# A change to a kernel

A Trainium2 kernel in raw Bass. Each change is traced through the code before it is run; then its result is given, and at the end why.

## The inputs

From the reference program:

~~~python
D_MODEL = 1024
BATCH = 1
SEQ = 256
DEPTH = 2
RMS_EPS = 1e-6
L2_EPS = 1e-6
NEG_INF = -1e30
DN_HEADS = 4
DN_HEAD_DIM = 128
DN_WIDTH = DN_HEADS * DN_HEAD_DIM
DN_CONV = 4
DN_CHUNK = 64
SC_GROUPS = 4
SC_WIDTH = SC_GROUPS * 128
SC_CONV = 3
SWA_Q_HEADS = 16
SWA_KV_HEADS = 2
SWA_HEAD_DIM = 64
SWA_WINDOW = 128
SWA_BLOCK = 128
FFN_DIM = 3584
N_EXPERTS = 8
TOP_K = 2
EXPERT_DIM = 3584
EVEN_IN_SIZES = (DN_WIDTH, DN_WIDTH, DN_WIDTH,
                 DN_WIDTH,
                 DN_HEADS, DN_HEADS,
                 SC_WIDTH, SC_WIDTH, SC_WIDTH)
EVEN_IN = sum(EVEN_IN_SIZES)
EVEN_MIX = DN_WIDTH + SC_WIDTH
ODD_IN_SIZES = (SWA_Q_HEADS * SWA_HEAD_DIM, SWA_KV_HEADS * SWA_HEAD_DIM, SWA_KV_HEADS * SWA_HEAD_DIM)
ODD_IN = sum(ODD_IN_SIZES)
ODD_MIX = SWA_Q_HEADS * SWA_HEAD_DIM
kernel_name = "hybrid_deltanet_shortconv_swa_moe"
_drawn_inputs = setup_inputs
def setup_inputs(seed: int = 0) -> dict:
    key = jax.random.key(seed)
    ks = iter(jax.random.split(key, 32))
    f32 = jnp.float32
    ne = (DEPTH + 1) // 2
    no = DEPTH // 2
    def dense(shape, fan_in):
        return jax.random.normal(next(ks), shape, f32) * (fan_in ** -0.5)
    def gain(shape):
        return 1.0 + 0.05 * jax.random.normal(next(ks), shape, f32)
    x = jax.random.normal(next(ks), (BATCH, SEQ, D_MODEL), f32)
    a_init = jax.random.uniform(next(ks), (ne, DN_HEADS), f32, 1.0, 16.0)
    dt = jnp.exp(jax.random.uniform(next(ks), (ne, DN_HEADS), f32,
                                    float(np.log(1e-3)), float(np.log(1e-1))))
    return {
        "x": x,
        "ev_norm1": gain((ne, D_MODEL)),
        "ev_w_in": dense((ne, D_MODEL, EVEN_IN), D_MODEL),
        "ev_conv_qkv": dense((ne, DN_CONV, 3 * DN_WIDTH), DN_CONV),
        "ev_a_log": jnp.log(a_init),
        "ev_dt_bias": dt + jnp.log(-jnp.expm1(-dt)),
        "ev_o_norm": gain((ne, DN_HEAD_DIM)),
        "ev_conv_sc": dense((ne, SC_CONV, SC_WIDTH), SC_CONV),
        "ev_w_out": dense((ne, EVEN_MIX, D_MODEL), EVEN_MIX),
        "ev_norm2": gain((ne, D_MODEL)),
        "ev_ffn_w1": dense((ne, D_MODEL, FFN_DIM), D_MODEL),
        "ev_ffn_w3": dense((ne, D_MODEL, FFN_DIM), D_MODEL),
        "ev_ffn_w2": dense((ne, FFN_DIM, D_MODEL), FFN_DIM),
        "od_norm1": gain((no, D_MODEL)),
        "od_w_in": dense((no, D_MODEL, ODD_IN), D_MODEL),
        "od_q_norm": gain((no, SWA_HEAD_DIM)),
        "od_k_norm": gain((no, SWA_HEAD_DIM)),
        "od_sinks": 0.5 * jax.random.normal(next(ks), (no, SWA_Q_HEADS), f32),
        "od_w_out": dense((no, ODD_MIX, D_MODEL), ODD_MIX),
        "od_norm2": gain((no, D_MODEL)),
        "od_router": dense((no, D_MODEL, N_EXPERTS), D_MODEL),
        "od_moe_w1": dense((no, N_EXPERTS, D_MODEL, EXPERT_DIM), D_MODEL),
        "od_moe_w3": dense((no, N_EXPERTS, D_MODEL, EXPERT_DIM), D_MODEL),
        "od_moe_w2": dense((no, N_EXPERTS, EXPERT_DIM, D_MODEL), EXPERT_DIM),
    }
def setup_inputs(seed=0):
    import zlib
    import numpy as np
    out = dict(_drawn_inputs(seed))
    spreads = {}
    factors = {'od_q_norm': 2.837, 'od_k_norm': 2.747, 'od_sinks': 16.594}
    for name, (base, spread) in spreads.items():
        noise = np.random.default_rng([zlib.crc32(name.encode()), seed]).standard_normal(out[name].shape)
        drawn = base * np.exp(spread * noise) if base else spread * noise
        out[name] = __import__('jax').numpy.asarray(drawn.astype(out[name].dtype))
    for name, factor in factors.items():
        out[name] = (out[name] * factor).astype(out[name].dtype)
    return out
~~~

## The kernel

This version passes the check below. Parts that the changes do not touch are left out, as marked.

~~~python
from contextlib import ExitStack
import numpy as np
import concourse.bass as bass
from concourse import mybir
F32 = mybir.dt.float32
F32R = mybir.dt.float32r
I32 = mybir.dt.int32
U32 = mybir.dt.uint32
ALU = mybir.AluOpType
ACT = mybir.ActivationFunctionType
AX = mybir.AxisListType
P = 128
D = 1024
T = 256
TT = T // P
KD = D // P
H = 4
GW = 512
F = 3584
# ... lines 20 to 22 left out
CAP = 3 * P // 4
# ... lines 24 to 26 left out
UNIT = KD * GW
HALF = UNIT // 2
NS = 3
# ... lines 30 to 36 left out
U_ROUTER = U_OUT1 + 2
U_MOE = U_ROUTER + 1
NB = 8
SB = 2
SBW = F // SB
STRIPS = 4
SW = P // STRIPS
SG = CAP // SW
SN = SBW // STRIPS
YN = D // STRIPS
SC = SBW // P
# ... lines 48 to 50 left out
RAW_USES = U_MOE // NS
EVEN_COL = {U_Q: 0, U_K: 512, U_V: 1024, U_Z: 1536, U_BG: 2056, U_CG: 2568, U_XIN: 3080}
C_ID, C_UI, C_US, C_ONE, C_IOTA, C_TOK, C_MAIN = 0, 128, 256, 384, 512, 640, 642
# ... lines 54 to 76 left out
def build_program(nc, a, out):
    with ExitStack() as ctx:
        def sb(name, shape, dt=F32):
            return ctx.enter_context(nc.sbuf_tensor(name, shape, dt))
        def sem(names):
            return [ctx.enter_context(nc.semaphore(n)) for n in names.split()]
        raw = [sb(f"raw{s}", [P, UNIT]) for s in range(NS)]
        whi, wlo, wide = [], [], []
# ... lines 85 to 89 left out
        hThi = sb("hThi", [P, KD, T], F32R)
        hTlo = sb("hTlo", [P, KD, T], F32R)
# ... lines 92 to 101 left out
        ident, upper, strict, ones, iota = (cst[:, c:c + P] for c in (C_ID, C_UI, C_US, C_ONE, C_IOTA))
# ... lines 103 to 110 left out
        def ar(at, *shape):
            return view(arena, at, *shape)
# ... lines 113 to 118 left out
        xn = ar(0, TT, D)
# ... lines 120 to 159 left out
        xg, ys = ar(0, D), ar(D, D)
        xghi, xglo = hThi[:, :, 0:CAP], hTlo[:, :, 0:CAP]
        ss, rs = sm(0, TT), sm(2, TT)
# ... lines 163 to 175 left out
        ps = [ctx.enter_context(nc.psum_tensor(f"ps{n}", [P, GW], F32)) for n in range(8)]
# ... lines 177 to 179 left out
        def by_slot(t):
            return t[:, 0:4 * CAP].rearrange("p (c i) -> p c i", i=CAP)
        def pairs(t):
            return t[:, :].rearrange("p (k t) -> p k t", k=2)
        raw_full = sem("raw_full0 raw_full1 raw_full2")
        hi_ready, lo_ready, unit_used = sem("hi_ready lo_ready unit_used")
# ... lines 186 to 190 left out
        rs_ready, gains_in = sem("rs_ready gains_in")
# ... lines 192 to 213 left out
        def split_hi(act, u, s, n, size=UNIT, halves=(0, 1)):
# ... lines 215 to 217 left out
            for h in halves:
                part = slice(h * size // 2, (h + 1) * size // 2)
                act.copy(whi[s][:, part], raw[s][:, part]).then_inc(hi_ready, 1)
        def split_lo(dve, u, s, size=UNIT, halves=(0, 1)):
            for h in halves:
                part = slice(h * size // 2, (h + 1) * size // 2)
# ... lines 224 to 230 left out
        def product(pe, to, lhi, llo, rhi, rlo, first, last):
            pe.matmul(to, lhi, rhi, start=first, stop=False)
            pe.matmul(to, lhi, rlo, start=False, stop=False)
            return pe.matmul(to, llo, rhi, start=False, stop=last)
        def tokens_by_columns(pe, u, to, tile, n=GW, s=None, left=None, fresh=None):
# ... lines 236 to 311 left out
        def column_block(w, c0, n=GW):
# ... lines 313 to 326 left out
        def first_loads(sp, u0, w1, w3, order=(0, 1, 2)):
# ... lines 328 to 339 left out
        def act_silu(act, tiles, u, g):
# ... lines 341 to 344 left out
            for t in range(tiles):
                act.activation(sil[rows, t, :], H1[t][rows, :], ACT.Silu,
                               scale=1.0 if tiles == 1 else rs[:, t:t + 1]).then_inc(sil_ready, 1)
        def act_aT(act, g, at=0):
# ... lines 349 to 359 left out
        def dve_aT(dve, g, at=0):
# ... lines 361 to 365 left out
        def pe_turn(pe, g, at=0):
# ... lines 367 to 370 left out
        def down(pe, to, s, half, first, last, at=0):
# ... lines 372 to 387 left out
        PROJ = [ps[4:6], ps[6:8], ps[0:2]]
# ... lines 389 to 393 left out
        BANKS = [0, 1, 0, 1, 0, 1, 2]
        PAIR = [slice(0, 2), slice(2, 4)]
        NAT = [4, 5, 2, 3]
# ... lines 397 to 414 left out
        def even_scalar(act):
# ... lines 416 to 431 left out
            def take(n, dst):
                act.wait_ge(unit_used, n + 1)
                for b in range(2):
                    act.copy(dst[:, PAIR[b], :], pairs(PROJ[BANKS[n]][b])).then_inc(proj_taken, 1)
# ... lines 436 to 441 left out
            for n in range(3):
                take(n, conv_in[n][:, :, 3:3 + T])
                act.wait_ge(proj_taken, 2 * n + 2)
                for c in range(H):
                    act.activation((Q, K, V)[n][:, c, :], conv_in[n][:, c, 0:T], ACT.Copy,
                                   scale=convw[:, H * n + c, 0:1]).then_inc(tap_ready, 1)
# ... lines 448 to 468 left out
            for b in range(2):
                act.wait_ge((z_half, unit_used)[b], (1, 7)[b])
                act.activation(zs[:, PAIR[b], :], pairs(PROJ[2][b]), ACT.Silu).then_inc(proj_taken, 1)
            for t, b in BLOCKS:
                act.wait_ge(tri_init, 2 * t + b + 1)
                act.copy(TB[t][:, 0, PAIR[b]], pair_of(ps[4 + 2 * t + b])).then_inc(T_ready, 1)
            for n in range(1, LEVELS):
                for t, b in BLOCKS:
                    act.wait_ge(m1_ps, 4 * (n - 1) + 2 * t + b + 1)
                    act.copy(M1[t][:, PAIR[b]], pair_of(ps[2 * t + b])).then_inc(m1_ready, 1)
                if n in (1, 2):
                    half = PAIR[n - 1]
                    act.copy(hThi[:, 4:8][:, half], ysc[:, half]).then_inc(mix_hi, 1)
            low, high = HALVES
            for t in range(TT):
                act.wait_ge(x_ps, t + 1)
                act.copy(Xoff[t][high], four(ps[t])[high]).then_inc(x_ready, 1)
            for t in range(TT):
# ... lines 487 to 490 left out
                act.activation(Bm[t][low, :, high], four(ps[4 + t])[low], ACT.Copy, scale=-1.0).then_inc(B_last, 1)
            act.wait_ge(u_ps, 1)
            act.copy(Vn[:, 0], heads(ps[0])).then_inc(u_ready, 1)
            act.wait_ge(u_ps, 3)
            act.copy(wT, heads(ps[2])).then_inc(u_ready, 1)
            act.wait_ge(s1_ps, 1)
            act.copy(S1, heads(ps[7])).then_inc(s1_ready, 1)
# ... lines 498 to 502 left out
            for t in range(TT):
                tok = slice(t * P, t * P + P)
                act.wait_ge(mix_ready, t + 1)
                act.copy(hThi[:, 0:4, tok], Q[:, :, tok]).then_inc(mix_hi, 1)
# ... lines 507 to 516 left out
        def even_vector(dve):
# ... lines 518 to 525 left out
            dve.tensor_tensor(wablo[:, :], wab, wabhi[:, :].bitcast(F32), ALU.subtract).then_inc(wab_lo, 1)
# ... lines 527 to 529 left out
            for n, part in enumerate(QUARTERS):
                dve.wait_ge(*((q_hi, n + 1) if n < 3 else (hi_ready, 2)))
                dve.tensor_tensor(wlo[U_Q][:, part], raw[U_Q][:, part], whi[U_Q][:, part].bitcast(F32),
                                  ALU.subtract).then_inc(*((q_lo, 1) if n < 3 else (lo_ready, 2)))
# ... lines 534 to 590 left out
            dve.wait_ge(unit_used, 5)
# ... lines 592 to 620 left out
            dve.wait_ge(unit_used, 6)
# ... lines 622 to 628 left out
            for n, (dst, scale) in enumerate(((KN[:, 0], kd), (KN[:, 1], kg), (Vn[:, 0], beta[:, 0, :]),
                                              (Vn[:, 1], beta[:, 1, :]))):
                dve.wait_ge(nat_ps, n + 1)
                dve.tensor_tensor(dst, heads(ps[NAT[n]]), along(scale, P), ALU.mult).then_inc(nat_ready, 1)
# ... lines 633 to 640 left out
            for t in range(TT):
                dve.wait_ge(kk_ps, 2 * t + 1)
                kk = heads(ps[NAT[2 * t]])
                for s in HALVES:
                    dve.tensor_tensor(Adiag[t][s], kk[s, :, s], Achunk[s, t, :, s], ALU.mult).then_inc(dve_step, 1)
# ... lines 646 to 650 left out
                dve.tensor_tensor(TB[t][:, 1], over_heads(eye64), Aoff[t], ALU.subtract).then_inc(B_ready, 2)
# ... lines 652 to 659 left out
            for n in range(1, LEVELS):
# ... lines 661 to 665 left out
                if n in (2, 3):
                    half = PAIR[n - 2]
                    dve.wait_ge(mix_hi, n - 1)
                    dve.tensor_tensor(hTlo[:, 4:8][:, half], ysc[:, half], hThi[:, 4:8][:, half].bitcast(F32),
                                      ALU.subtract).then_inc(mix_lo, 1)
                for t in range(TT):
# ... lines 672 to 676 left out
                    dve.tensor_tensor(x, x, four(ps[4 + 2 * t])[rows], ALU.subtract).then_inc(T_ready, 2)
                    dve.wait_ge(B_ready, j)
                    x = TB[t][:, 1]
                    dve.tensor_tensor(x, x, four(ps[5 + 2 * t]), ALU.subtract).then_inc(B_ready, 2)
# ... lines 681 to 685 left out
            dve.tensor_tensor(Vn[:, 1], Vn[:, 1], heads(ps[5]), ALU.subtract).then_inc(vnew_ready, 1)
# ... lines 687 to 701 left out
            for t in range(TT):
                tok = slice(t * P, t * P + P)
                dve.wait_ge(mix_hi, 3 + t)
                dve.tensor_tensor(hTlo[:, 0:4, tok], Q[:, :, tok], hThi[:, 0:4, tok].bitcast(F32),
                                  ALU.subtract).then_inc(mix_lo, 1)
# ... lines 707 to 709 left out
            for n in range(4):
# ... lines 711 to 715 left out
                dve.wait_ge((out_ps, unit_used)[t], (h + 1, U_OUT0 + h + 1)[t])
                x = xres[:, t, h * GW:h * GW + GW]
                dve.tensor_tensor(x, x, OUT0[h][t][:, :], ALU.add).then_inc(out_added, 1)
        def even_tensor(pe):
# ... lines 720 to 733 left out
            def project(n, cs=range(H)):
# ... lines 735 to 738 left out
                for c in cs:
                    ch = slice(c * P, c * P + P)
                    to = pairs(PROJ[BANKS[n]][c // 2])[:, c % 2, :]
# ... lines 742 to 748 left out
                if H - 1 in cs:
                    ins.then_inc(unit_used, 1)
# ... lines 751 to 757 left out
            def project_first():
# ... lines 759 to 767 left out
                ins.then_inc(unit_used, 1)
# ... lines 769 to 806 left out
            for n in range(4):
                pe.wait_ge(nat_ready, n + 1)
                t = n // 2
                tok = slice(t * P, t * P + P)
# ... lines 811 to 816 left out
            def project_out(h, t, ks):
                s, tok = (U_OUT0 + h) % NS, slice(t * P, t * P + P)
# ... lines 819 to 912 left out
            for h in range(2):
                for t in range(TT):
                    ins = project_out(h, t, range(H))
                    ins.then_inc(*((delta_done, 1) if (h, t) == (1, 1) else ((out_ps, unit_used)[t], 1)))
            pe_turn_x(pe, 1, 0)
            project_out(1, 1, range(H, KD)).then_inc(unit_used, 1)
# ... lines 919 to 931 left out
        def dense_scalar(act):
# ... lines 933 to 935 left out
            act.wait_ge(rs_ready, 1)
            split_hi(act, u0 + 2, 2, n0)
            act_silu(act, TT, u0, 0)
            def turned(i, banks=H1):
                for t in range(TT):
                    act.wait_ge(aT_ps, 2 * i + t + 1)
                    if t and not (isinstance(i, int) and i == 0):
                        act.wait_ge(unit_used, down_unit(i - 1) + 1)
                    act.copy(aThi[:, t], heads(banks[t])).then_inc(aThi_ready, 1)
# ... lines 945 to 961 left out
        def dense_vector(dve):
# ... lines 963 to 966 left out
            def add_y(n):
# ... lines 968 to 970 left out
                else:
                    dve.wait_ge(unit_used, down_unit(NF - 1) + 1)
                x = xres[:, t, h * GW:h * GW + GW]
                dve.tensor_tensor(x, x, y_of(t, h), ALU.add).then_inc(y_added, 1)
            def turned(i, banks=H1):
                for t in range(TT):
                    dve.wait_ge(aThi_ready, 2 * i + t + 1)
                    dve.tensor_tensor(aTlo[:, t], heads(banks[t]), aThi[:, t].bitcast(F32),
                                      ALU.subtract).then_inc(aTlo_ready, 1)
# ... lines 980 to 1000 left out
        def dense_tensor(pe):
            def up(u, s, to, free=None):
# ... lines 1003 to 1006 left out
                ins.then_inc(unit_used, 1)
            def up_first(t, ks):
                wh, wl = band(whi[0], KD, GW), band(wlo[0], KD, GW)
                tok = slice(t * P, t * P + P)
# ... lines 1011 to 1036 left out
            up_first(1, high).then_inc(unit_used, 1)
            up(u0 + 1, 1, H3)
            def step(i, first=False):
# ... lines 1040 to 1052 left out
                ins.then_inc(unit_used, 1)
# ... lines 1054 to 1057 left out
            for n, (t, h) in enumerate(YQ):
                ins = down_part(NF - 1, 2, t, h, False, True)
                ins.then_inc(y_done if n < 3 else unit_used, 1)
                if n == 2:
                    pe_turn_x(pe, 2, 0)
        (qkv_ps, qkv_taken, h_sq, h_ms, h_rt, k_ready, qT_ps, qT_ready, kT_ready, sc_ps, neg_max,
         p_ready, pT_ps, pT_ready, pT_late, av_ps, es_in, es_exp, recip_ready, recip_ps, recip_taken, ao_ready, aoT_hi, aoT_lo, mask_ready) = sem(
# ... lines 1065 to 1070 stand in the diff
        QBANK = [7, 6, 0, 1]
        BLOCK = [(0, 0), (1, 0), (0, 1), (1, 1)]
        def group(j):
            t, b = BLOCK[j // 2]
# ... lines 1075 to 1080 left out
        def ao(m):
            t, b = BLOCK[m]
            return qkv[:, t, b * GW:b * GW + GW].rearrange("p (c i) -> p c i", c=4)
        def ao_place(m):
            t, b = BLOCK[m]
            return slice(4 * b, 4 * b + 4), slice(t * P, t * P + P)
# ... lines 1087 to 1094 left out
        def odd_scalar(act):
# ... lines 1096 to 1100 left out
            act.wait_ge(rs_ready, 2)
            def take_turned(b):
                act.wait_ge(qT_ps, b + 2)
                act.activation(qT[:, 2 * b:2 * b + 2, :], pairs(ps[QBANK[b]]), ACT.Copy, scale=qgain).then_inc(qT_ready, 1)
            act.wait_ge(mask_in, 16)
            act.copy(mask_r, masks).then_inc(mask_ready, 1)
            act.copy(ident_r, ident).then_inc(mask_ready, 1)
            act.activation(zero_r, ident, ACT.Copy, scale=0.0).then_inc(mask_ready, 1)
            def head_root(c):
                hs = GROUPS[c][2]
                act.wait_ge(h_ms, c + 1)
                act.activation(hrs[:, :, hs], hss[:, :, hs], ACT.Sqrt, scale=float(HD) if c else 1.0).then_inc(h_rt, 1)
            late = U_OUT1 + 1
            def exps(j, four=range(4)):
# ... lines 1115 to 1119 left out
                for h in four:
                    hh = 4 * g + h
                    at, to = (h // 2) * keys, place(h) * keys
                    act.activation(prob[j % 2][:, to:to + keys], ps[2 * (j % 2) + h % 2][:, at:at + keys], ACT.Exp,
                                   scale=hrs[:, t, hh:hh + 1], bias=nmax[t][:, hh:hh + 1], accum_out=rsum[t][:, hh:hh + 1]).then_inc(p_ready, 1)
# ... lines 1125 to 1128 left out
            for c, (col, n, hs) in enumerate(GROUPS):
                for t in range(TT):
                    if t == 0:
                        act.wait_ge(qkv_ps, c + 1)
                    else:
                        act.wait_ge(unit_used, U_IN1 + c + 1)
                    act.activation(qkv[:, t, col:col + n], (KV_PS[t] if c == 0 else ps[2 * c + t])[:, 0:n], ACT.Copy,
                                   scale=rs[:, t:t + 1]).then_inc(qkv_taken, 1)
# ... lines 1137 to 1152 left out
            def turned_late(j):
                act.wait_ge(pT_ps, j + 1)
                act.wait_ge(av_ps, j - 1)
                act.copy(probT[j % 2][:, 4:8, :], ps[5][:, :].rearrange("p (c i) -> p c i", c=4)).then_inc(pT_late, 1)
            def take_recips(m):
                act.wait_ge(recip_ps, m + 1)
                act.wait_ge(ao_ready, m)
                act.copy(recip_cols, heads(RECIP)).then_inc(recip_taken, 1)
            def out_hi(m):
                ks, tok = ao_place(m)
                act.wait_ge(ao_ready, m + 1)
                act.copy(hThi[:, ks, tok], ao(m)).then_inc(aoT_hi, 1)
# ... lines 1165 to 1182 left out
            turned_late(6)
            exps(7, (2, 3))
            out_hi(2)
            turned_late(7)
# ... lines 1187 to 1198 stand in the diff
            link(dve.tensor_scalar(neg_sinks, sinks, -1.0, None, ALU.mult))
            def take_turned(b):
                dve.wait_ge(qT_ps, b + 2)
                dve.tensor_scalar(qT[:, 2 * b:2 * b + 2, :], pairs(ps[QBANK[b]]), qgain, None, ALU.mult).then_inc(qT_ready, 1)
            def maxima(j):
# ... lines 1204 to 1206 left out
                hs = slice(4 * g, 4 * g + 4)
# ... lines 1208 to 1221 left out
            def recips(m):
                t, b = BLOCK[m]
                hs = slice(8 * b, 8 * b + 8)
# ... lines 1225 to 1236 left out
            def out_lo(m):
                ks, tok = ao_place(m)
                dve.wait_ge(aoT_hi, m + 1)
                dve.tensor_tensor(hTlo[:, ks, tok], ao(m), hThi[:, ks, tok].bitcast(F32),
                                  ALU.subtract).then_inc(aoT_lo, 1)
# ... lines 1242 to 1292 left out
                if j % 2:
                    if j < 7:
                        sink_terms(j // 2 + 1)
                    outputs(j // 2)
# ... lines 1297 to 1307 stand in the diff
                    for t in range(TT):
                        ins = pe.transpose(pairs(ps[QBANK[b]])[:, k % 2, t * P:t * P + P],
                                           qkv[:, t, k * P:k * P + P], ident)
                ins.then_inc(qT_ps, 1)
            def keys_values():
                s, n = U_IN1 % NS, GROUPS[0][1]
                wh, wl = band(whi[s], KD, n), band(wlo[s], KD, n)
                for b in range(4):
                    pe.wait_ge(lo_ready, 2 * U_IN1 + b // 2 + 1)
                    pe.wait_ge(hT_ready, 8 + b + 1)
                    for t in range(TT):
                        tok = slice(t * P, t * P + P)
                        for k in (2 * b, 2 * b + 1):
                            ins = product(pe, KV_PS[t][:, 0:n], hThi[:, k, tok], hTlo[:, k, tok], wh[:, k], wl[:, k],
                                          k == 0, k == KD - 1)
                        if b == 3:
                            ins.then_inc((qkv_ps, unit_used)[t], 1)
                    if b == 0:
                        pe_turn_x(pe, 2, 1)
            def scores(j):
# ... lines 1328 to 1333 left out
                for h in range(4):
                    hh = 4 * g + h
                    rows = slice(HD * (hh % 2), HD * (hh % 2) + HD)
# ... lines 1337 to 1340 left out
            def queries(t, ks):
                s, tok = (U_IN1 + 2) % NS, slice(t * P, t * P + P)
# ... lines 1343 to 1347 left out
            for c, (col, n, hs) in enumerate(GROUPS):
                if c == 0:
                    keys_values()
                if c == 2:
# ... lines 1352 to 1362 left out
                    queries(1, range(KD)).then_inc(unit_used, 1)
                for t in range(TT if c == 1 else 0):
                    ins = tokens_by_columns(pe, U_IN1 + c, ps[2 * c + t][:, 0:n], t, n=n)
                    ins.then_inc((qkv_ps, unit_used)[t], 1)
# ... lines 1367 to 1382 left out
            def values(j):
                t, g = group(j)
                b, part = g // 2, 2 * (g % 2)
# ... lines 1386 to 1404 left out
            def project_out(h, t, ks):
                s, tok = (U_OUT1 + h) % NS, slice(t * P, t * P + P)
                wh, wl = band(whi[s], KD, GW), band(wlo[s], KD, GW)
                pe.wait_ge(lo_ready, 2 * (U_OUT1 + h) + 2)
                for k in ks:
                    pe.wait_ge(aoT_lo, t + 1 + 2 * (k // 4))
                    ins = product(pe, OUT[t][h][:, :], hThi[:, k, tok], hTlo[:, k, tok], wh[:, k], wl[:, k],
                                  k == 0, k == KD - 1)
                return ins
            for j in range(8):
# ... lines 1415 to 1419 left out
                elif j < 6:
# ... lines 1421 to 1433 left out
            project_out(0, 1, range(KD)).then_inc(unit_used, 1)
            project_out(1, 1, range(KD // 2))
            pe_turn_x(pe, 3, 0)
            project_out(1, 1, range(KD // 2, KD)).then_inc(unit_used, 1)
        (rt_in, rt_exp, rank_in, rank_ps, flag_ready, sel_ready, ix_ps, ix_ready, xn_out, xg_in, xg_ps, gate_ready,
# ... lines 1439 to 1445 stand in the diff
        old_in, y_group, tok_ready = sem("old_in y_group tok_ready")
# ... lines 1447 to 1453 stand in the diff
        YS = [ps[6][:, 0:YN], ps[6][:, YN:2 * YN], ps[7][:, 0:YN]]
        Y_LAST = [ps[n][:, 0:YN] for n in (6, 7, 0)]
        INDEX = ps[7][:, YN:YN + 2]
        silu3, gated = ar(2048, SG, SN), ar(5888, SG, SN)
        def slots_of(t):
            return Psel[:, t, 0:CAP]
        def strip(j):
            return slice(SW * j, SW * j + SW)
        out_t = out[0].rearrange("(t p) d -> p t d", p=P)
        def is_at(e, n):
            return isinstance(e, int) and e == n
        def start_of(e):
            return 0 if is_at(e, 0) else (UP_UNITS + DOWN_UNITS) * SB * e - DOWN_UNITS
        def up_at(e, b):
            if is_at(e, 0):
                return UP_UNITS * b
            return (UP_UNITS + DOWN_UNITS) * b
        def down_at(e, b):
            if b == 0:
                return e, SB * UP_UNITS if is_at(e, 0) else SB * UP_UNITS + DOWN_UNITS
            return e + 1, 0 if is_at(e, NE - 1) else UP_UNITS
        def unit(q, e, at):
            return U_MOE + U_PASS * q + start_of(e) + at
        def shifted(e, at):
            return at if is_at(e, 0) else at + NB - DOWN_UNITS
        def buffer(e, at):
            return shifted(e, at) % NB
        def fills(q, e, at):
            s = buffer(e, at)
            before = (0 if is_at(e, 0) else SB * (UP_UNITS + DOWN_UNITS) // NB * e - 1) + U_PASS // NB * q
            return (RAW_USES if s < NS else 0) + before + shifted(e, at) // NB + 1
# ... lines 1485 to 1490 left out
        def experts_sync(sp):
            def put(q, e, at, k, n, source):
                s, u = buffer(e, at), unit(q, e, at)
# ... lines 1494 to 1501 stand in the diff
            def up(q, e, b):
                for i in range(UP_UNITS):
                    w, k0 = (w1m, w3m)[i // 4], 2 * (i % 4)
                    put(q, e, up_at(e, b) + i, 2, SBW, w[bass.ds(e, 1), :, k0:k0 + 2, SBW * b:SBW * b + SBW].rearrange(
                        "e p k n -> p (e k) n"))
            def down(q, e, b):
                x, at = down_at(e, b)
                for i in range(DOWN_UNITS):
                    c0, n = SC * b + 4 * i, down_rows(i)
                    put(q, x, at + i, n, D, w2m[bass.ds(e, 1), :, c0:c0 + n, :].rearrange("e p c n -> p (e c) n"))
            def expert(q, e):
                up(q, e, 0)
                if not is_at(e, 0):
# ... lines 1515 to 1530 left out
        def experts_gpsimd(pool):
# ... lines 1532 to 1534 left out
            pool.dma_start(xn_rows.rearrange("(t p) d -> p t d", p=P), xn).then_inc(xn_out, 16)
            def gather(n):
# ... lines 1537 to 1540 left out
                pool.indirect_dma_start(xg[0:CAP], None, xn_rows, bass.IndirectOffsetOnAxis(
                    ap=slot_tok[0:CAP, n:n + 1], axis=0)).then_inc(xg_in, 16)
            def scatter_add(n):
                pool.wait_ge(ys_ready, SG * STRIPS * (n + 1))
                pool.wait_ge(sc_sent, 16 * n + 16)
                taken = min(CAP, T - CAP * (n // NE))
                pool.indirect_dma_start(out[0], bass.IndirectOffsetOnAxis(ap=slot_tok[0:taken, n:n + 1], axis=0),
                                        ys[0:taken], None, compute_op=ALU.add).then_inc(sc_sent, 16)
            def gather_sums(n):
                pool.wait_ge(xg_ps, n + 1)
                pool.wait_ge(sc_sent, 16 * n + 16)
                pool.indirect_dma_start(xg[0:CAP], None, out[0], bass.IndirectOffsetOnAxis(
                    ap=slot_tok[0:CAP, n:n + 1], axis=0)).then_inc(old_in, 16)
            def scatter(n):
                pool.wait_ge(ys_ready, SG * STRIPS * (n + 1))
                taken = min(CAP, T - CAP * (n // NE))
# ... lines 1557 to 1574 left out
                pool.wait_ge(sc_sent, 16 * PASSES * NE + 16)
            pool.wait_ge(sc_sent, 16 * NE + 16)
        def experts_scalar(act):
# ... lines 1578 to 1585 stand in the diff
            def silu(q, e, b):
                act.wait_ge(unit_used, unit(q, e, up_at(e, b) + UP_UNITS // 2))
                m = blocks(q, e, b)
                for g in range(SG):
                    if not is_at(m, 0):
                        act.wait_ge(h_gated, SG * m - SG + g + 1)
                    act.activation(silu3[:, g], H1S[g][:, 0:SN], ACT.Silu).then_inc(h_sil, 1)
            def expert_out(q, e):
                n = NE * q + e
                x, at = down_at(e, 1)
                act.wait_ge(unit_used, unit(q, x, at + DOWN_UNITS))
                act.wait_ge(sc_sent, 16 * n + 16)
                for g in range(SG):
                    for j in (0, 1):
                        act.activation(ys[strip(g), YN * j:YN * j + YN], YS[g][strip(j)], ACT.Copy,
                                       scale=slot_gate[strip(g), bass.ds(n, 1)]).then_inc(ys_ready, 1)
            def expert(q, e):
                silu(q, e, 0)
                if not is_at(e, 0):
                    expert_out(q, e - 1)
                silu(q, e, 1)
                if not is_at(e, NE - 1):
# ... lines 1608 to 1621 left out
        def experts_vector(dve):
# ... lines 1623 to 1629 left out
            dve.wait_ge(unit_used, U_ROUTER + 1)
# ... lines 1631 to 1647 left out
            dve.tensor_tensor(second, v[2], v[0], ALU.subtract).then_inc(rt_in, 1)
# ... lines 1649 to 1671 left out
                link(dve.tensor_tensor(gate, oh1, along(v[0], NE), ALU.mult))
                link(dve.tensor_tensor(tmp, oh2, along(v[1], NE), ALU.mult))
                dve.tensor_tensor(tok_gate[:, :, 0:NE, 1], gate, tmp, ALU.add).then_inc(tok_ready, 1)
            def select(q, e, n):
# ... lines 1676 to 1681 stand in the diff
                                      ALU.is_equal).then_inc(sel_ready, 1)
            def link2(ins, n):
                ins.then_inc(rcol_ready, 1)
                dve.wait_ge(rcol_ready, n + 1)
            def indexed(n):
                dve.wait_ge(ix_ps, n + 1)
                dve.tensor_copy(slot_tok[0:CAP, bass.ds(n, 1)], INDEX[0:CAP, 0:1]).then_inc(ix_ready, 1)
                dve.tensor_copy(slot_gate[0:CAP, bass.ds(n, 1)], INDEX[0:CAP, 1:2]).then_inc(gate_ready, 1)
            def gathered(n):
                dve.wait_ge(xg_ps, n + 1)
                dve.tensor_copy(xT[:, 4:8, :], by_slot(FIRST[1])).then_inc(xT_ready, 1)
            def activations(q, e, b):
                m = blocks(q, e, b)
                dve.wait_ge(unit_used, unit(q, e, up_at(e, b) + UP_UNITS))
                for g in range(SG):
                    dve.wait_ge(h_sil, SG * m + g + 1)
                    if not is_at(m, 0):
                        dve.wait_ge(aT_turned, SG * m - SG + g + 1)
                    dve.tensor_tensor(gated[:, g], silu3[:, g], H3S[g][:, 0:SN], ALU.mult).then_inc(h_gated, 1)
                for g in range(SG):
                    dve.wait_ge(h_gated, SG * m + g + 1)
                    dve.transpose(aT[b][:, g], gated[:, g]).then_inc(aT_turned, 1)
            def expert_out(q, e):
# ... lines 1705 to 1707 left out
                dve.wait_ge(unit_used, unit(q, x, at + DOWN_UNITS))
                dve.wait_ge(sc_sent, 16 * n + 16)
                for g in range(SG):
                    for j in (2, 3):
                        dve.tensor_scalar(ys[strip(g), YN * j:YN * j + YN], YS[g][strip(j)],
                                          slot_gate[strip(g), bass.ds(n, 1)], None, ALU.mult).then_inc(ys_ready, 1)
            def expert(q, e):
                n = NE * q + e
                if not is_at(e, NE - 1):
                    select(q, e + 1, n + 1)
                activations(q, e, 0)
                if not is_at(e, 0):
                    expert_out(q, e - 1)
                if not is_at(e, NE - 1):
                    indexed(n + 1)
                activations(q, e, 1)
                if not is_at(e, NE - 1):
                    gathered(n + 1)
            def last_out(q):
# ... lines 1727 to 1729 left out
                for g in range(SG):
                    if g < SG - 1:
                        dve.wait_ge(y_group, (SG - 1) * q + g + 1)
                    else:
                        dve.wait_ge(unit_used, U_MOE + U_PASS * (q + 1))
                    for j in range(STRIPS):
                        col = slice(YN * j, YN * j + YN)
                        dve.scalar_tensor_tensor(ys[strip(g), col], Y_LAST[g][strip(j)], slot_gate[strip(g), n:n + 1],
                                                 xg[strip(g), col], ALU.mult, ALU.add).then_inc(ys_ready, 1)
            def moe(q):
                n0 = NE * q
                select(q, 0, n0)
                if q == 0:
# ... lines 1743 to 1746 left out
                    dve.tensor_scalar(flag[0:1, 0:1], cnt[0:1, 0:1], float(CAP), None,
# ... lines 1748 to 1758 left out
            more = dve.value_load(flag[0:1, 0:1], min_val=0, max_val=1)
            with dve.If(more == 1):
                for q in range(1, PASSES):
# ... lines 1762 to 1767 stand in the diff
            for b in range(4):
                pe.wait_ge(hT_ready, 12 + b + 1)
# ... lines 1770 to 1775 stand in the diff
            pe.wait_ge(rt_rows, 1)
# ... lines 1777 to 1782 stand in the diff
            pe.matmul(ps[6][:, NE:2 * NE], strict, chosen[:, 1, :], start=True, stop=False)
            pe.matmul(ps[6][:, NE:2 * NE], ones, chosen[:, 0, :], start=False, stop=True)
# ... lines 1785 to 1790 stand in the diff
                pe.wait_ge(tok_ready, 1)
                if not is_at(n, 0):
                    pe.wait_ge(gate_ready, n)
                for t in range(TT):
                    ins = pe.matmul(INDEX[0:CAP], slots_of(t),
                                    tok_gate[:, t, bass.ds(e, 1), :].rearrange("p n c -> p (n c)"),
                                    start=t == 0, stop=t == 1)
                ins.then_inc(ix_ps, 1)
            def turn_in(n):
                pe.wait_ge(xg_in, 16 * n)
                pe.wait_ge(h_sil, SG * SB * n)
                for k in range(KD):
                    ins = pe.transpose(by_slot(FIRST[k // 4])[:, k % 4, :], xg[0:CAP, k * P:k * P + P], ident[0:CAP, 0:CAP])
                ins.then_inc(xg_ps, 1)
            def gather_first():
                pe.wait_ge(sel_ready, TT)
                pe.wait_ge(xn_ready, 2 * TT)
                for k in range(KD):
                    for t in range(TT):
# ... lines 1810 to 1815 stand in the diff
                    at = up_at(e, b) + i
                    s = buffer(e, at)
                    w = weights(s, 2, SBW).rearrange("p k (b j i) -> p k j b i", j=STRIPS, i=SW)
                    to = (H1S, H3S)[i // 4]
# ... lines 1820 to 1831 stand in the diff
                to, shared = (Y_LAST, ()) if is_at(e, NE - 1) else (YS, (0, 1))
                if shared and b == 0 and 0 in units:
                    pe.matmul(ps[6][:, :].rearrange("p (h k) -> p h k", h=2), zero_r,
                              over_heads(mask_r.rearrange("p a i -> p (a i)"), 2), start=True, stop=False)
                for i in units:
# ... lines 1837 to 1840 left out
                    order = [(c, g) for c in range(down_rows(i)) for g in range(SG)]
                    for c, g in sorted(order, key=lambda cg: cg[1]) if final else order:
                        cc = 4 * i + c
                        if cc == 0:
                            pe.wait_ge(aT_turned, SG * blocks(q, e, b) + g + 1)
                        for j in range(STRIPS):
                            ins = pe.matmul(to[g][strip(j)], aT[b][:, g, SW * cc:SW * cc + SW],
                                            w[:, c, YN * j:YN * j + YN],
                                            start=b == 0 and cc == 0 and g not in shared, stop=b == SB - 1 and cc == SC - 1 and not (shared and g == 0))
                        if final and c == down_rows(i) - 1 and g < SG - 1:
                            ins.then_inc(y_group, 1)
                    ins.then_inc(unit_used, 1)
            def expert(q, e):
                n = NE * q + e
                pe.wait_ge(xT_ready, 2 * n + 2)
                up(q, e, 0)
                if not is_at(e, 0):
                    down(q, e - 1, 1)
                up(q, e, 1, range(UP_UNITS // 2))
                if not is_at(n, 0):
                    pe.wait_ge(ys_ready, SG * STRIPS * n)
                if not is_at(e, NE - 1):
                    index(q, e + 1)
                up(q, e, 1, range(UP_UNITS // 2, UP_UNITS))
                if is_at(e, NE - 1):
                    pe.wait_ge(h_sil, SG * SB * (n + 1))
# ... lines 1867 to 1948 left out
~~~

## The check

Each version is built for the chip and then run in the instruction-level simulator with its race detector on. The run must end, and the outputs must be finite and agree with the reference within bounds. A version can fail by a data race, a semaphore race, a deadlock, NaN or inf, wrong values, a read of memory that it has not written, or a refusal by the build. The simulator fills memory that was never written with NaN and refuses most reads of bytes that still belong to an earlier tile.

## Change 1, to the kernel above

~~~diff
--- before.py
+++ after.py
@@ -1065,6 +1065,10 @@
             "qkv_ps qkv_taken h_sq h_ms h_rt k_ready qT_ps qT_ready kT_ready sc_ps neg_max "
             "p_ready pT_ps pT_ready pT_late av_ps es_in es_exp recip_ready recip_ps recip_taken ao_ready aoT_hi aoT_lo mask_ready")
         QK = QH + KVH
+        DENSE = [1, 2, 3, 4, 5]
+        dense_hi, dense_lo_ready, dense_ps, dense_taken = sem("dense_hi dense_lo_ready dense_ps dense_taken")
+        def dense_raw(k):
+            return raw[k // 2][:, (k % 2) * SBW:(k % 2) * SBW + GW]
         def place(h):
             return 2 * (h % 2) + h // 2
         GROUPS = [(QH * HD, 2 * KVH * HD, slice(QH, QK)), (0, GW, slice(0, QH // 2)), (GW, GW, slice(QH // 2, QH))]
@@ -1187,12 +1191,21 @@
             take_recips(3)
             out_hi(3)
             act.dma_start(route_gain, a["od_norm2"].to_broadcast([P, D])).then_inc(gain_in, 16)
+            for k in DENSE:
+                act.wait_ge(raw_full[k // 2], 16 * (RAW_USES + 1))
+                act.copy(whi[2][:, k * GW:k * GW + GW], dense_raw(k)).then_inc(dense_hi, 1)
             act_turned(act, 3, 0)
             for t in range(TT):
                 act_square(act, 3, 0, t)
             act_square(act, 3, 1, 0)
         def odd_vector(dve):
             link = linker(dve)
+            def dense_lo(ks):
+                for k in ks:
+                    dve.wait_ge(dense_hi, DENSE.index(k) + 1)
+                    part = slice(k * GW, k * GW + GW)
+                    dve.tensor_tensor(wlo[2][:, part], dense_raw(k), whi[2][:, part].bitcast(F32),
+                                      ALU.subtract).then_inc(dense_lo_ready, 1)
             dve_turned(dve, 2, 1)
             dve_root(dve, 2, link)
             lo_u(dve, U_IN1 + 2)
@@ -1297,11 +1310,13 @@
             out_lo(3)
             for n in range(4):
                 if n == 3:
+                    dense_lo(DENSE[:3])
                     dve_turned(dve, 3, 0)
                 t, h = divmod(n, 2)
                 dve.wait_ge((out_ps, unit_used)[t], (3 + h, U_OUT1 + h + 1)[t])
                 x = xres[:, t, h * GW:h * GW + GW]
                 dve.tensor_tensor(x, x, OUT[t][h][:, :], ALU.add).then_inc(out_added, 1)
+            dense_lo(DENSE[3:])
         def odd_tensor(pe):
             def turn_q(b):
                 for k in (2 * b, 2 * b + 1):
@@ -1439,7 +1454,9 @@
          ys_ready, sc_sent, rcol_ready) = sem(
             "rt_in rt_exp rank_in rank_ps flag_ready sel_ready ix_ps ix_ready xn_out xg_in xg_ps gate_ready "
             "ys_ready sc_sent rcol_ready")
-        FIRST = ps[0:2]
+        FIRST = ps[2:4]
+        dense_rows = ar(2048, TT, GW)
+        GATHERED = GW // STRIPS
         second = sm(468, TT)
         by_expert = Psel[0:NE].rearrange("p t i -> p (t i)")
         rt_rows, rt_ps = sem("rt_rows rt_ps")
@@ -1447,7 +1464,7 @@
         xT_ready, h_sil, h_gated, aT_turned = sem("xT_ready h_sil h_gated aT_turned")
         W = raw + wide[0:NB - NS]
         w_full = raw_full + sem("w_full3 w_full4 w_full5 w_full6 w_full7")
-        W_FREE = {3: U_MOE - 2, 4: U_MOE - 2, 5: U_MOE - 1, 6: U_MOE - 1, 7: U_MOE}
+        W_FREE = {3: U_MOE - 2, 4: U_MOE - 2, 5: U_MOE - 1, 6: U_MOE - 1}
         xT = ar(4640, KD, CAP)
         aT = [ar(7232 + SG * SN * n, SG, SN) for n in range(SB)]
         H1S, H3S = ps[0:SG], ps[SG:2 * SG]
@@ -1494,8 +1511,10 @@
                 if q == 0 and is_at(e, 0) and at < NB:
                     if at < NS:
                         sp.wait_ge(lo_ready, 2 * (u - NS + 1))
+                    elif at < NB - 1:
+                        sp.wait_ge(unit_used, W_FREE[at])
                     else:
-                        sp.wait_ge(unit_used, W_FREE[at])
+                        sp.wait_ge(dense_ps, TT)
                 else:
                     sp.wait_ge(unit_used, u - NB + 1)
                 sp.dma_start(weights(s, k, n), source).then_inc(w_full[s], 16)
@@ -1578,8 +1597,14 @@
             act_turned(act, 3, 1)
             act_square(act, 3, 1, 1)
             act_root(act, 3)
+            def dense_out(t):
+                act.wait_ge(dense_ps, t + 1)
+                act.activation(dense_rows[:, t, :], ps[t][:, :], ACT.Copy, scale=rs[:, t:t + 1]).then_inc(dense_taken, 1)
+            act.wait_ge(rs_ready, 3)
+            dense_out(0)
             act.wait_ge(rt_in, 1)
             act.activation(second, second, ACT.Exp).then_inc(rt_exp, 1)
+            dense_out(1)
             def gathered(n):
                 act.wait_ge(xg_ps, n + 1)
                 act.copy(xT[:, 0:4, :], by_slot(FIRST[0])).then_inc(xT_ready, 1)
@@ -1676,6 +1701,8 @@
                 if not is_at(n, 0):
                     dve.wait_ge(ix_ps, n)
                     dve.wait_ge(sel_ready, 2 * n)
+                    if is_at(n, 1):
+                        dve.wait_ge(unit_used, U_MOE + 1)
                 link2(dve.tensor_copy(rcol, slot_of[:, :, bass.ds(e, 1)].rearrange("p t n -> p (t n)")), n)
                 for t in range(TT):
                     dve.tensor_scalar(slots_of(t), iota[:, 0:CAP], float(CAP * q), rcol[:, t:t + 1], ALU.add,
@@ -1762,6 +1789,15 @@
                     moe(q)
             dve.nop()
         def experts_tensor(pe):
+            def dense(t, ks):
+                tok = slice(t * P, t * P + P)
+                for k in ks:
+                    if t == 0:
+                        pe.wait_ge(dense_lo_ready, DENSE.index(k) + 1)
+                    part = slice(k * GW, k * GW + GW)
+                    ins = product(pe, ps[t][:, :], hThi[:, k, tok], hTlo[:, k, tok], whi[2][:, part], wlo[2][:, part],
+                                  k == DENSE[0], k == DENSE[-1])
+                return ins
             s = U_ROUTER % NS
             wh, wl = band(whi[s], KD, NE), band(wlo[s], KD, NE)
             pe.wait_ge(lo_ready, 2 * U_ROUTER + 2)
@@ -1770,6 +1806,10 @@
                 for k in (2 * b, 2 * b + 1):
                     ins = product(pe, ps[4][0:NE, 0:T], wh[:, k], wl[:, k], hThi[:, k, :], hTlo[:, k, :],
                                   k == 0, k == KD - 1)
+                if b < 3:
+                    ins = dense(0, [k for k in DENSE if k // 2 == b])
+                    if b == 2:
+                        ins.then_inc(dense_ps, 1)
                 if b == 0:
                     pe_turn_x(pe, 3, 1)
             ins.then_inc(unit_used, 1)
@@ -1777,6 +1817,7 @@
             for t in range(TT):
                 ins = pe.transpose(ps[5][:, t * NE:t * NE + NE], by_expert[:, t * P:t * P + P], ident[0:NE, 0:NE])
             ins.then_inc(rt_ps, 1)
+            dense(1, DENSE[:3])
             pe.wait_ge(rank_in, 1)
             chosen = lgt[8]
             pe.matmul(ps[6][:, 0:NE], strict, chosen[:, 0, :], start=True, stop=True)
@@ -1785,6 +1826,7 @@
             for t in range(TT):
                 ins = pe.matmul(ps[6][:, 32:32 + NE], ones, chosen[:, t, :], start=t == 0, stop=t == 1)
             ins.then_inc(rank_ps, 1)
+            dense(1, DENSE[3:]).then_inc(dense_ps, 1)
             def index(q, e):
                 n = NE * q + e
                 pe.wait_ge(sel_ready, 2 * n + 2)
@@ -1810,6 +1852,15 @@
                         ins = pe.matmul(by_slot(FIRST[k // 4])[:, k % 4, :], xn[:, t, k * P:k * P + P], slots_of(t),
                                         start=t == 0, stop=t == TT - 1)
                 ins.then_inc(xg_ps, 1)
+            def gather_dense():
+                pe.wait_ge(dense_taken, TT)
+                for g in range(SG):
+                    for t in range(TT):
+                        for j in range(STRIPS):
+                            pe.matmul(H1S[g][strip(j), 0:GATHERED].rearrange("p (b i) -> p b i", i=SW),
+                                      slots_of(t)[:, strip(g)],
+                                      dense_rows[:, t].rearrange("p (b j i) -> p j b i", j=STRIPS, i=SW)[:, j],
+                                      start=False, stop=False)
             def up(q, e, b, units=range(UP_UNITS)):
                 m = blocks(q, e, b)
                 for i in units:
@@ -1820,12 +1871,16 @@
                     if i % 4 == 0 and not is_at(m, 0):
                         pe.wait_ge((h_sil, h_gated)[i // 4], SG * m)
                     pe.wait_ge(w_full[s], 16 * fills(q, e, at))
+                    dense_part = q == 0 and is_at(m, 0) and i < 4
                     for kk in range(2):
                         k = 2 * (i % 4) + kk
+                        c0 = GATHERED if dense_part and k in DENSE else 0
                         for g in range(SG):
                             for j in range(STRIPS):
-                                ins = pe.matmul(to[g][strip(j), 0:SN].rearrange("p (b i) -> p b i", i=SW),
-                                                xT[:, k, strip(g)], w[:, kk, j], start=k == 0, stop=k == KD - 1)
+                                ins = pe.matmul(to[g][strip(j), c0:SN].rearrange("p (b i) -> p b i", i=SW),
+                                                xT[:, k, strip(g)], w[:, kk, j, c0 // SW:], start=k == 0, stop=k == KD - 1)
+                        if dense_part and k == 0:
+                            gather_dense()
                     ins.then_inc(unit_used, 1)
             def down(q, e, b, units=range(DOWN_UNITS), last=False):
                 x, at = down_at(e, b)
~~~

### Trace

1. The hunks in order.
 - Constants: `DENSE` = 1..5, four new semaphores, and `dense_raw(k)`, a 512-column slice of `raw[k // 2]`.
 - odd_scalar: five copies into `whi[2]`, counted by `dense_hi`.
 - odd_vector: `dense_lo` into `wlo[2]`, three before the turn at n == 3 and two after the adds.
 - Expert constants: `FIRST` moves from `ps[0:2]` to `ps[2:4]`; `dense_rows` is new at arena 2048; `GATHERED` = 128; `W_FREE` loses key 7.
 - experts_sync: buffer 7 waits on `dense_ps` instead.
 - experts_scalar: `dense_out` moves `ps[t]` to `dense_rows`, scaled by `rs`.
 - select: an extra wait on `unit_used` for n == 1.
 - experts_tensor: `dense(t, ks)` into `ps[0]` and `ps[1]`, `gather_dense` into `H1S`, and narrower columns in `up`.

2. Which columns are precomputed? SBW = 1792, SW = 32, STRIPS = 4, so one half has 14 blocks of 128 columns. The first 512 are blocks 0..3 and each strip holds 4·32 = 128 = `GATHERED` of them. `w[:, kk, j, c0 // SW:]` starts at block 4, leaving 10·32 = 320 columns, and the output `c0:SN` is 448 − 128 = 320. Shapes and places agree.

3. Is `dense_raw` the right data? Unit i of w1 carries k0 = 2i in two rows of 1792. For k = 1 the slice is `raw[0]` from column 1792; for k = 3, `raw[1]` from 1792; for k = 5, `raw[2]` from 1792. The wait is 16·(RAW_USES + 1), equal to `16 * fills(0, 0, at)` for at < 3. Refills wait on `unit_used` of units that the PE issues after `dense` has waited for `dense_lo_ready`, so they follow both raw readers.

4. Does `whi[2]` collide with the router? `RAW_USES = U_MOE // NS` serves all three slots, which fits U_MOE divisible by 3, so `U_ROUTER % NS` is 2. The router band has KD·NE = 64 columns at 0..63. The dense parts occupy 512..3071. They are disjoint. The earlier tenant, unit U_IN1 + 2, is finished with by `queries`, and `take_recips(3)` on the scalar engine follows outputs that depend on those queries.

5. Can the loads close a cycle? The load into `raw[2]` waits `lo_ready` 2·U_MOE, the router's low half. The scalar engine waits for this load before `act_turned(act, 3, 0)`. The router's low split is in left-out lines; if it precedes the adds, nothing cycles. Buffer 7 waits for `dense_ps` 2, which comes after `rank_in`. On the scalar engine `dense_out(0)` needs only `dense_ps` 1, and `rt_exp` is sent before `dense_out(1)` waits for 2. The visible chain advances. Whether norm 3 raises `rs_ready` to 3 is left out; the uses of 1 and 2 for norms 1 and 2 fit it.

6. Are the router sums disturbed? The router accumulates in `ps[4]` and dense in `ps[0]`, separate banks, so `start` in one leaves the other's bits alone. For b = 0, 1, 2 the parts are [1], [2, 3], [4, 5], each behind the matching `hT_ready`. At b = 3 `ins` is the router product again, so `unit_used` is attached correctly. `OUT`'s banks are left out, so the last reader of `ps[0]` and `ps[1]` before dense cannot be checked.

7. Does `gather_dense` accumulate correctly? At k = 0, c0 is 0 because 0 is not in `DENSE`, so `start=True` clears each strip's quadrant and writes all 448 columns. The gather then uses `start=False` onto columns 0..127 whose bits are set. By the Trainium skill's PSUM page such a matmul adds. Later k = 1..5 skip those columns, while 6 and 7 cover all 448. The sum is complete.

8. Are `Psel` and `dense_rows` safe? `dense_rows` spans 2048..3071, above xn (0..2047). `silu3` later covers 2048..3391, and its writer waits for unit 4, after the gather. `select(0, 1, 1)` would overwrite the slots being read; `dve.wait_ge(unit_used, U_MOE + 1)` puts it after unit 0, whose last matmul follows the gather, and matmuls complete in program order. Closed.

9. What does the moved `FIRST` touch? SG = 96 // 32 = 3, so `H1S` = `ps[0:3]` and `H3S` = `ps[3:6]`. The new `FIRST[0]` is `ps[2]`, which is `H1S[2]`; `FIRST[1]` is `ps[3]`, which is `H3S[0]`. The old pair lay wholly inside `H1S`. For n = 0 the tile is filled by `gather_first` before any expert product. For n ≥ 1 `turn_in(n)` writes it with transposes into columns 0..383.

10. What orders `turn_in` after readers of `ps[3]`? Its waits are `pe.wait_ge(xg_in, 16 * n)` and `pe.wait_ge(h_sil, SG * SB * n)`. Take n = 1: `h_sil` 6 says the scalar engine finished both silu blocks of expert 0, which covers `H1S`. The reader of `ps[3]` is the vector engine: `dve.tensor_tensor(gated[:, g], silu3[:, g], H3S[g][:, 0:SN], ALU.mult).then_inc(h_gated, 1)` with g = 0, block m = 1. It starts after `h_sil` 4 and signals `h_gated` 4. `turn_in` does not wait for `h_gated`.

11. Could another edge imply it? `silu` of block m waits `h_gated` up to SG·m only, so `h_sil` 6 implies `h_gated` 3, the previous block. `xg_in` follows `indexed(1)`, which the vector engine issues before `activations(0, 0, 1)`. `down(0, 0, 0)` waits `aT_turned` 1..3, block 0 again. The first `aT_turned` wait for block 1 is in `down(0, 0, 1)`, issued inside expert 1 after `up(1, 0)`. Expert 1 begins with `pe.wait_ge(xT_ready, 2 * n + 2)` = 4, which needs `turn_in(1)`. So `turn_in` must precede that wait. The `h_gated` wait in `up` for H3 units also comes later. The call site lies in left-out lines, but its placement is bounded by these dependencies, and no printed wait supplies the edge.

12. Is it a real conflict? Both accesses cover `ps[3]` columns 0..383 over shared partitions: a vector read of 448 columns and a PE write. The Trainium skill's PSUM page calls for semaphore guarding by bank and quadrant, since the engines are independent. In time the gate of g = 0 may usually finish before the silu of g = 2, but that is timing, not an order; a vector engine that starts late after `h_sil` 4 overlaps the write, or even reads transposed rows. The same gap recurs at each later `turn_in` between two experts of one pass.

13. Weighing: column arithmetic, accumulation, `Psel` reuse and the visible waits close. Left-out lines keep small doubts about `OUT`'s banks and the router split. The moved `FIRST` puts `ps[3]` under a wait that only covers `H1S`. The forecast is a data race between the vector read of `H3S[0]` in the second block of an expert and the transposes for the next.

Verdict before the run: it fails with a data race (chance of passing: 10 in 100).

### Result

The version failed with a data race.

~~~text
PsumBankConflict: PSUM bank conflict (core 0): PE WRITE(ps3) and the earlier DVE READ(ps3) both use PSUM bank 3, partitions 0-31, and nothing orders them: the earlier instruction is DVE instruction #485 and engine PE is only synchronized with DVE instructions through #484.
Prior Instruction I-3041 : DVE TensorTensor wait:S[aT_turned]>=1 out=[dt.float32@arena_set+5888:[[10304, 128], [1, 448]]] in=[dt.float32@arena_set+2048:[[10304, 128], [1, 448]], dt.float32@ps3_set:[[512, 128], [1, 448]]] op=AluOpType.mult  update:S[h_gated]++1
Current Instruction I-6821 :  PE Matmult out=[dt.float32@ps3_set:[[512, 128], [1, 96]]] in=[dt.float32@cst_set:[[642, 96], [1, 96]], dt.float32@arena_set+512:[[10304, 96], [1, 128]]] start_tensor_calc=True stop_tensor_calc=True is_transpose=True tile_size=(128, 128) tile_position=(0, 0) 
~~~

## Trying a fix

Steps 10 to 12 found this: DVE #485 is the `H3S[0]` gate of block 1, and PE I-6821 is a transpose from `turn_in(1)` into `FIRST[1]`, both on `ps[3]`. A repair can supply the missing `h_gated` edge, and `turn_in` covers every expert.

~~~diff
--- before.py
+++ after.py
@@ -1842,4 +1842,5 @@
                 pe.wait_ge(xg_in, 16 * n)
                 pe.wait_ge(h_sil, SG * SB * n)
+                pe.wait_ge(h_gated, SG * SB * n)
                 for k in range(KD):
                     ins = pe.transpose(by_slot(FIRST[k // 4])[:, k % 4, :], xg[0:CAP, k * P:k * P + P], ident[0:CAP, 0:CAP])
~~~

For n = 1 the wait asks for 6, the gates of both blocks of expert 0, so the transposes follow every read of `ps[3]`. The gates precede `gathered(n)` on the vector engine, and `index` is followed directly by the last up units, so no cycle is visible. `xT_ready` protects both banks afterwards and also puts `dense_out` before the products. Left-out calls and the accuracy of the sums, which the race stopped short of, remain the small risk. Chance of passing: 87 in 100.

The patched version passed the check.

The patched version passed: the `ps[3]` conflict is gone, though it was not run on a chip. It cures the race but orders more than needed. Its 6 also counts the gates of g = 1 and 2, on `ps[4]` and `ps[5]`, so the transposes wait for those too; at n = 1, 4 would do. "covers every expert" goes too far: by step 9 the first tile comes from `gather_first`.

## Why change 1 failed

The Trainium skill's PSUM page rules that two engines must be kept apart by bank and quadrant. An overlap raises `PSUM_COLLISION` and corrupts the reads. Before the change, `FIRST = ps[0:2]` lay inside `H1S`, whose readers are the silus that `h_sil` counts. On a chip a run could read wrong values, though the multiply likely often ends first (not run).

The trace in hindsight. Steps 9 to 12 decided it, and the run bears out the conflict that they name. Step 12's guess that the gate of g = 0 may usually finish before the silu of g = 2 has no support: `activations` waits for all eight up units of the block, `silu` only for the first four, so `h_sil` 6 can arrive before that gate has started.

Step 5 rested on a left-out router split and an unseen `rs_ready` count, step 6 on the unseen banks of `OUT`, step 11 on an unseen call site of `turn_in`. The patched version keeps the dense banks, loads and waits, so the doubts of steps 5 and 6 close for the simulator only.

To carry over. When a PSUM tile is moved to other banks, list every other engine that reads or writes the same quadrants of the new banks, in the same and in later loop trips, and check that the waits order the tile's accesses against those, directly or through a chain of other waits, and not only against the readers of the old banks.
